# Timing of the spill of convolved and rotated q/k to DRAM, and its place relative to the attention loads

A Trainium2 kernel in Tile, reviewed for correctness before it was run.

## The reference

~~~python
import jax, jax.numpy as jnp
from jax import lax
import numpy as np
D_MODEL = 1024
BATCH = 1
SEQ = 1024
DEPTH = 2
D_INNER = 2 * D_MODEL
D_MLSTM = D_INNER // 2
D_RET = D_INNER - D_MLSTM
N_HEADS_MLSTM = 4
N_HEADS_RET = 4
HD_M = D_MLSTM // N_HEADS_MLSTM
HD_R = D_RET // N_HEADS_RET
CONV_K = 4
CHUNK = 64
EPS = 1e-6
ROPE_BASE = 10000.0
D_IN_PROJ = 5 * D_MLSTM + 2 * N_HEADS_MLSTM + 4 * D_RET
kernel_name = 'hybrid_mlstm_retention_parallel_heads'
def rmsnorm(x, g):
    xf = x.astype(jnp.float32)
    y = xf * lax.rsqrt(jnp.mean(xf * xf, axis=-1, keepdims=True) + EPS)
    return (y * g.astype(jnp.float32)).astype(x.dtype)
def head_layernorm(h, g, n_heads):
    B, S, W = h.shape
    hf = h.astype(jnp.float32).reshape(B, S, n_heads, W // n_heads)
    mu = jnp.mean(hf, axis=-1, keepdims=True)
    var = jnp.mean(jnp.square(hf - mu), axis=-1, keepdims=True)
    y = ((hf - mu) * lax.rsqrt(var + EPS)).reshape(B, S, W)
    return (y * g.astype(jnp.float32)).astype(h.dtype)
def causal_dwconv(x, w, b):
    S = x.shape[1]
    xp = jnp.pad(x, ((0, 0), (CONV_K - 1, 0), (0, 0)))
    y = xp[:, 0:S] * w[0]
    for t in range(1, CONV_K):
        y = y + xp[:, t:t + S] * w[t]
    return y + b
def split_cols(p):
    sizes = [D_MLSTM] * 5 + [N_HEADS_MLSTM] * 2 + [D_RET] * 4
    idx = np.cumsum(sizes)[:-1].tolist()
    return jnp.split(p, idx, axis=-1)
def to_chunks(t):
    B, S, H, d = t.shape
    return t.reshape(B, S // CHUNK, CHUNK, H, d).transpose(1, 0, 3, 2, 4)
def from_chunks(t):
    NC, B, H, L, d = t.shape
    return t.transpose(1, 0, 3, 2, 4).reshape(B, NC * L, H * d)
def gate_chunks(t):
    B, S, H = t.shape
    return t.reshape(B, S // CHUNK, CHUNK, H).transpose(1, 0, 3, 2)
def rotary(t, positions):
    d = t.shape[-1]
    inv_freq = 1.0 / (ROPE_BASE ** jnp.linspace(0.0, 1.0, d // 2, dtype=jnp.float32))
    ang = positions.astype(jnp.float32)[..., None] * inv_freq
    cos = jnp.cos(ang)[:, :, None, :].astype(t.dtype)
    sin = jnp.sin(ang)[:, :, None, :].astype(t.dtype)
    t1, t2 = jnp.split(t, 2, axis=-1)
    return jnp.concatenate([t1 * cos - t2 * sin, t2 * cos + t1 * sin], axis=-1)
def mlstm_chunkwise(q, k, v, i_pre, f_pre):
    B, S, H, d = q.shape
    k = k * (d ** -0.5)
    li = gate_chunks(i_pre.astype(jnp.float32))
    lf = gate_chunks(jax.nn.log_sigmoid(f_pre.astype(jnp.float32)))
    causal = jnp.tril(jnp.ones((CHUNK, CHUNK), dtype=bool))
    def step(carry, inp):
        C, n, m = carry
        qj, kj, vj, lij, lfj = inp
        b = jnp.cumsum(lfj, axis=-1)
        a = b + m[..., None]
        g = b[..., :, None] - b[..., None, :] + lij[..., None, :]
        g = jnp.where(causal, g, -jnp.inf)
        m_row = jnp.maximum(a, jnp.max(g, axis=-1))
        w_intra = jnp.exp(g - m_row[..., None])
        w_inter = jnp.exp(a - m_row)
        s = jnp.einsum('bhld,bhsd->bhls', qj, kj) * w_intra
        num = (jnp.einsum('bhls,bhsv->bhlv', s, vj)
               + w_inter[..., None] * jnp.einsum('bhvk,bhlk->bhlv', C, qj))
        den = jnp.sum(s, axis=-1) + w_inter * jnp.einsum('bhk,bhlk->bhl', n, qj)
        h = num / jnp.maximum(jnp.abs(den), jnp.exp(-m_row))[..., None]
        bL = b[..., -1]
        g_end = bL[..., None] - b + lij
        m_new = jnp.maximum(bL + m, jnp.max(g_end, axis=-1))
        w_end = jnp.exp(g_end - m_new[..., None])
        decay = jnp.exp(bL + m - m_new)
        C_new = decay[..., None, None] * C + jnp.einsum('bhs,bhsv,bhsk->bhvk', w_end, vj, kj)
        n_new = decay[..., None] * n + jnp.einsum('bhs,bhsk->bhk', w_end, kj)
        return (C_new, n_new, m_new), h.astype(q.dtype)
    init = (jnp.zeros((B, H, d, d), jnp.float32),
            jnp.zeros((B, H, d), jnp.float32),
            jnp.zeros((B, H), jnp.float32))
    _, hs = lax.scan(step, init, (to_chunks(q), to_chunks(k), to_chunks(v), li, lf))
    return from_chunks(hs)
def retention_chunkwise(q, k, v):
    B, S, H, d = q.shape
    k = k * (d ** -0.5)
    log_gamma = jnp.log(1.0 - 2.0 ** (-5.0 - jnp.arange(H, dtype=jnp.float32)))
    pos = jnp.arange(CHUNK, dtype=jnp.float32)
    diff = pos[:, None] - pos[None, :]
    Dmat = jnp.where(diff >= 0, jnp.exp(log_gamma[:, None, None] * jnp.maximum(diff, 0.0)), 0.0)
    xi = jnp.exp(log_gamma[:, None] * (pos + 1.0))
    zeta = jnp.exp(log_gamma[:, None] * (CHUNK - 1.0 - pos))
    g_chunk = jnp.exp(log_gamma * CHUNK)
    def step(R, inp):
        qj, kj, vj = inp
        s = jnp.einsum('bhld,bhsd->bhls', qj, kj) * Dmat
        o = (jnp.einsum('bhls,bhsv->bhlv', s, vj)
             + xi[..., None] * jnp.einsum('bhlk,bhkv->bhlv', qj, R))
        R_new = g_chunk[:, None, None] * R + jnp.einsum('bhsk,bhsv->bhkv', kj * zeta[..., None], vj)
        return R_new, o.astype(q.dtype)
    init = jnp.zeros((B, H, d, d), jnp.float32)
    _, os_ = lax.scan(step, init, (to_chunks(q), to_chunks(k), to_chunks(v)))
    return from_chunks(os_)
def setup_inputs(seed: int = 0) -> dict:
    key = jax.random.key(seed)
    ks = jax.random.split(key, 16)
    f32 = jnp.float32
    x = jax.random.normal(ks[0], (BATCH, SEQ, D_MODEL), f32)
    c = jax.random.normal(ks[1], (BATCH, D_MODEL), f32)
    offset = jax.random.randint(ks[2], (BATCH, 1), 0, 4096, dtype=jnp.int32)
    positions = offset + jnp.arange(SEQ, dtype=jnp.int32)[None, :]
    w_ada = jax.random.normal(ks[3], (DEPTH, D_MODEL, 3 * D_MODEL), f32) * (0.5 * D_MODEL ** -0.5)
    b_ada = jax.random.normal(ks[4], (DEPTH, 3 * D_MODEL), f32) * 0.02
    norm_g = 1.0 + 0.02 * jax.random.normal(ks[5], (DEPTH, D_MODEL), f32)
    w_in = jax.random.normal(ks[6], (DEPTH, D_MODEL, D_IN_PROJ), f32) * (D_MODEL ** -0.5)
    conv_w = jax.random.normal(ks[7], (DEPTH, CONV_K, 2 * D_MLSTM), f32) * (CONV_K ** -0.5)
    conv_b = jax.random.normal(ks[8], (DEPTH, 2 * D_MLSTM), f32) * 0.02
    b_igate = jax.random.normal(ks[9], (DEPTH, N_HEADS_MLSTM), f32) * 0.1
    b_fgate = (jnp.linspace(3.0, 6.0, N_HEADS_MLSTM, dtype=f32)[None, :]
               + 0.1 * jax.random.normal(ks[10], (DEPTH, N_HEADS_MLSTM), f32))
    gn_m = 1.0 + 0.02 * jax.random.normal(ks[11], (DEPTH, D_MLSTM), f32)
    gn_r = 1.0 + 0.02 * jax.random.normal(ks[12], (DEPTH, D_RET), f32)
    w_out = jax.random.normal(ks[13], (DEPTH, D_INNER, D_MODEL), f32) * (D_INNER ** -0.5)
    final_g = 1.0 + 0.02 * jax.random.normal(ks[14], (D_MODEL,), f32)
    return {'x': x, 'c': c, 'positions': positions, 'w_ada': w_ada, 'b_ada': b_ada,
            'norm_g': norm_g, 'w_in': w_in, 'conv_w': conv_w, 'conv_b': conv_b,
            'b_igate': b_igate, 'b_fgate': b_fgate, 'gn_m': gn_m, 'gn_r': gn_r,
            'w_out': w_out, 'final_g': final_g}
def reference(x, c, positions, w_ada, b_ada, norm_g, w_in, conv_w, conv_b,
              b_igate, b_fgate, gn_m, gn_r, w_out, final_g):
    B, S, _ = x.shape
    c_act = jax.nn.silu(c)
    for l in range(DEPTH):
        ada = c_act @ w_ada[l] + b_ada[l]
        shift, scale, gate = jnp.split(ada, 3, axis=-1)
        h = rmsnorm(x, norm_g[l]) * (1.0 + scale[:, None, :]) + shift[:, None, :]
        p = h @ w_in[l]
        mq, mk, mv, mo, mz, mi, mf, rq, rk, rv, rz = split_cols(p)
        qk = jax.nn.silu(causal_dwconv(jnp.concatenate([mq, mk], axis=-1), conv_w[l], conv_b[l]))
        mq_c, mk_c = jnp.split(qk, 2, axis=-1)
        cell = mlstm_chunkwise(mq_c.reshape(B, S, N_HEADS_MLSTM, HD_M),
                               mk_c.reshape(B, S, N_HEADS_MLSTM, HD_M),
                               mv.reshape(B, S, N_HEADS_MLSTM, HD_M),
                               mi + b_igate[l], mf + b_fgate[l])
        y_m = jax.nn.sigmoid(mo) * head_layernorm(cell, gn_m[l], N_HEADS_MLSTM) * jax.nn.silu(mz)
        rq_h = rotary(rq.reshape(B, S, N_HEADS_RET, HD_R), positions)
        rk_h = rotary(rk.reshape(B, S, N_HEADS_RET, HD_R), positions)
        ret = retention_chunkwise(rq_h, rk_h, rv.reshape(B, S, N_HEADS_RET, HD_R))
        y_r = head_layernorm(ret, gn_r[l], N_HEADS_RET) * jax.nn.silu(rz)
        y = jnp.concatenate([y_m, y_r], axis=-1) @ w_out[l]
        x = x + gate[:, None, :] * y
    return rmsnorm(x, final_g)
_drawn_inputs = setup_inputs
def setup_inputs(seed=0):
    import zlib
    import numpy as np
    out = dict(_drawn_inputs(seed))
    spreads = {}
    factors = {'norm_g': 6.316,
     'conv_b': 64.0,
     'b_igate': 200.0,
     'gn_m': 22.254,
     'gn_r': 8.0,
     'final_g': 24.489}
    for name, (base, spread) in spreads.items():
        noise = np.random.default_rng([zlib.crc32(name.encode()), seed]).standard_normal(out[name].shape)
        drawn = base * np.exp(spread * noise) if base else spread * noise
        out[name] = __import__('jax').numpy.asarray(drawn.astype(out[name].dtype))
    for name, factor in factors.items():
        out[name] = (out[name] * factor).astype(out[name].dtype)
    return out
~~~

## The kernel before

This version passed the check below.

Parts that the change does not touch are left out, as marked.

~~~python
import math
from contextlib import ExitStack
import numpy as np
import concourse.bass as bass
import concourse.tile as tile
from concourse import mybir
from concourse.masks import make_identity
from concourse._compat import with_exitstack
F32 = mybir.dt.float32
F32R = mybir.dt.float32r
I32 = mybir.dt.int32
AF = mybir.ActivationFunctionType
ALU = mybir.AluOpType
PSUM = bass.MemoryType.PSUM
DRAM = bass.MemoryType.DRAM
P = 128
D = 1024
T = 1024
DEPTH = 2
HD = 256
NH = 4
KT = D // P
HALF = 512
CH = 256
NCH = T // CH
EPS = 1e-6
OFF_MQ, OFF_MK, OFF_MV, OFF_MO, OFF_MZ, OFF_I = 0, 1024, 2048, 3072, 4096, 5120
OFF_RQ, OFF_RK, OFF_RV, OFF_RZ = 5128, 6152, 7176, 8200
MAG_Q = 1.5 * 2.0 ** 17
MAG_I = 1.5 * 2.0 ** 23
BIG = 1e30
NB = 59
NACC = 12
NW = 5
NR = 12
WHOLE = (0, 3)
# ... lines 37 to 40 left out
GAMMA = [1.0 - 2.0 ** (-5.0 - h) for h in range(NH)]
C_FREQ = 0
C_GS = 1
C_EPS = 9
C_KS = 17
N_CONST = 29
# ... lines 47 to 67 left out
def tile_hybrid_trunk(ctx, tc, x, xt, c, positions, w_ada, b_ada, norm_g, w_in, w_blk, w_val, conv_w, conv_b,
                      b_igate, b_fgate, gn_m, gn_r, w_out, final_g, consts, out):
    nc = tc.nc
    V, A, G, PE, Q = nc.vector, nc.scalar, nc.gpsimd, nc.tensor, nc.sync
    x = x[0]
    out = out[0]
    cst = ctx.enter_context(tc.tile_pool(name="cst", bufs=1))
    big = ctx.enter_context(tc.tile_pool(name="big", bufs=NB))
    wrk = ctx.enter_context(tc.tile_pool(name="wrk", bufs=2))
    dpool = ctx.enter_context(tc.tile_pool(name="dram", bufs=1, space=DRAM))
    pp = ctx.enter_context(tc.tile_pool(name="pp", bufs=4, space=PSUM))
    pa = ctx.enter_context(tc.tile_pool(name="pa", bufs=4, space=PSUM))
# ... lines 80 to 83 left out
    def bt(dt=F32, n=512):
        return big.tile([P, n], dt, tag="b", name=nm("b"))
    def wt(tag, n, bufs, dt=F32):
        t = wrk.tile([P, 516 if tag == "acc" else n], dt, tag=tag, bufs=bufs, name=nm(tag))
        return t[:, 0:n] if tag == "acc" else t
    def ps_a():
        return pa.tile([P, 512], F32, tag="a", name=nm("pa"))
    def ps_x():
        return pp.tile([P, 512], F32, tag="x", bufs=2, name=nm("px"))
    def ps_z():
        return pp.tile([P, 512], F32, tag="z", bufs=2, name=nm("pz"))
# ... lines 95 to 100 left out
    planned = [False]
    def late(ins):
        if planned[0]:
            tc.keep_in_program_order(ins)
        return ins
    class Later:
        def __getattr__(self, name):
            call = getattr(nc.vector, name)
            return lambda *a, **k: late(call(*a, **k))
    clock = [0]
    pending = []
    def launch(gen, delay=0, last=0):
        uid[0] += 1
        pending.append([clock[0] + delay, uid[0] + last * 1000000, gen])
    def tick():
        clock[0] += 1
        while True:
            due = [p for p in pending if p[0] <= clock[0]]
            if not due:
                return
            p = min(due, key=lambda q: (q[0], q[1]))
            try:
                p[0] = clock[0] + next(p[2])
            except StopIteration:
                pending.remove(p)
    def begin(gen):
        launch(gen, next(gen), 1)
    def drain():
        while pending:
# ... lines 130 to 137 left out
    ident = cst.tile([P, P], F32, tag="ident", name="ident")
    make_identity(nc, ident)
    ones = cst.tile([P, 1], F32, tag="ones", name="ones")
    V.memset(ones, 1.0)
    mhalf = cst.tile([P, 4], F32, tag="mhalf", name="mhalf")
    V.memset(mhalf, -0.5)
    rmask = cst.tile([P, 384], F32, tag="rmask", name="rmask")
    V.memset(rmask, 1.0)
    ones_r = cst.tile([P, P], F32R, tag="ones_r", name="ones_r")
# ... lines 147 to 149 left out
    kc = cst.tile([P, N_CONST], F32, tag="kc", name="kc")
    Q.dma_start(kc, consts)
    xdr = [dpool.tile([D, HALF], F32, name=f"xdr{i}") for i in range(2)]
    ndr = [[[dpool.tile([8, 32, HALF], F32, name=f"ndr{l}_{h}_{i}") for i in range(2)] for h in range(8)]
           for l in range(DEPTH)]
    gdr = [[[[dpool.tile([P, HALF], F32, name=f"gdr{l}_{h}_{m}_{i}") for i in range(2)] for m in range(2)]
            for h in range(8)] for l in range(DEPTH)]
    kdr = [[[dpool.tile([HD, HALF], F32, name=f"kdr{l}_{h}_{i}") for i in range(2)] for h in range(8)]
           for l in range(DEPTH)]
    qdr, kfr = ([[[dpool.tile([HD, HALF], F32, name=f"{n}{l}_{h}_{i}") for i in range(2)] for h in range(8)]
                 for l in range(DEPTH)] for n in ("qdr", "kfr"))
    vdr = [[[dpool.tile([2 * CH, HD], F32, name=f"vdr{l}_{h}_{j}") for j in range(NCH)] for h in range(8)]
           for l in range(DEPTH)]
    gbd = [dpool.tile([P, HALF], F32, name=f"gbd{i}") for i in range(2)]
    mdr = [dpool.tile([NH, T], F32, name=f"mdr{l}") for l in range(DEPTH)]
    ring = [cst.tile([P, 4 * 258], F32R, tag=f"ring{i}", name=f"ring{i}") for i in range(2)]
# ... lines 166 to 168 left out
    gsh = [cst.tile([P, 2, KT], F32, tag=f"gsh{l}", name=f"gsh{l}") for l in range(DEPTH)]
# ... lines 170 to 174 left out
    def load_head_rows(l):
# ... lines 176 to 180 left out
        bg = cst.tile([P, 1], F32, tag=f"bg{l}", name=f"bg{l}")
# ... lines 182 to 184 left out
    def ada_cols(l, rows):
        cl = cst.tile([P, P], F32, tag=f"cols{l}", name=f"cols{l}")
# ... lines 187 to 207 left out
    cact = cst.tile([P, KT], F32, tag="cact", name="cact")
    cth = cst.tile([P, KT], F32, tag="cth", name="cth")
# ... lines 210 to 235 left out
    def ada_sums(l, g, acc, pt):
        for which in range(2):
            for i in range(2):
                PE.matmul(pt[:, 4 * g + 2 * which + i:4 * g + 2 * which + i + 1],
                          acc[:, which * 256 + i * P:which * 256 + (i + 1) * P], ones, start=True, stop=True)
    def ada_rows(l, c0, accs):
        acc = wt("acc", 512, NACC)
        accs.append(acc)
        for k in range(KT):
# ... lines 245 to 247 left out
            if k == 0:
                late(V.tensor_scalar(acc, raw, cact[:, 0:1], None, ALU.mult))
            else:
                late(V.scalar_tensor_tensor(acc, raw, cact[:, k:k + 1], acc, ALU.mult, ALU.add))
    def ada_columns_later(l):
        cl = cols[l][0]
        for half in range(2):
            k = 4 * half
            for which in range(2):
                accs = []
                yield from ada_rows(l, which * D + half * 512, accs)
                yield 1
                pt = ps_a()
                for i in range(4):
                    PE.matmul(pt[:, i:i + 1], accs[0][:, i * P:(i + 1) * P], ones, start=True, stop=True)
                yield 1
                if which:
                    t1 = wt("sm1", 4, 2)
                    V.scalar_tensor_tensor(t1, pt[:, 0:4], 1.0, cl[:, 112 + k:116 + k], ALU.add, ALU.add)
# ... lines 267 to 269 left out
    def gate_rows(l):
        for half in range(2):
            accs = []
            yield from ada_rows(l, 2 * D + half * 512, accs)
            brow = wt("acc", 512, NACC)
            Q.dma_start(brow[0:1, :], b_ada[l, 2 * D + half * 512:2 * D + (half + 1) * 512].unsqueeze(0))
# ... lines 276 to 290 left out
    def adaptive(l, gcol, gb):
        if l + 1 < DEPTH:
            yield from ada_columns_later(l + 1)
            yield from gate_cols(l, gcol)
        else:
            yield from gate_rows(l)
    def gate_cols(l, gcol):
        for half in range(2):
            accs = []
            yield from ada_rows(l, 2 * D + half * 512, accs)
            yield 2
            pt = ps_a()
# ... lines 303 to 361 left out
    rdr = [[dpool.tile([P, HALF], F32, name=f"rdr{i}{j}") for i in range(2)] for j in range(2)]
    def rotary_tables():
        V = Later()
# ... lines 365 to 368 left out
        for n in range(4):
# ... lines 370 to 389 left out
            parts = ((1, 0.0, tmp), (0, 0.25, a1))
            for which, sh, dst in parts:
                if sh:
                    V.tensor_scalar(turn, turn, sh, None, ALU.add)
# ... lines 394 to 396 left out
                V.tensor_scalar(dst, dst, 0.49999994, -0.49999994, ALU.min, ALU.max)
            for which, sh, dst in parts:
                Q.dma_start(rdr[which][i][:, cs], dst)
            yield 1
    def gate_raw(l):
# ... lines 402 to 405 left out
    def gate_weights(gr):
# ... lines 407 to 409 left out
        for w in w3:
            late(A.activation(w[:, :, 4:32], ones.unsqueeze(1).to_broadcast([P, KT, 28]), AF.Copy, scale=0.0))
        for a, b in ((0, 4), (32, 0)):
            late(A.copy(w3[0][:, :, a:a + 4], gr3[:, :, b:b + 4]))
            late(V.tensor_tensor(w3[1][:, :, a:a + 4], gr3[:, :, b:b + 4], f(w3[0][:, :, a:a + 4]), ALU.subtract))
        return wg
    def gate_units(wg, hT, pgs):
# ... lines 417 to 422 left out
    def gate_chain(l, pgs, gt):
        V = Later()
        bg = cols[l][1]
        COL = wt("COL", 8 * 16, 1)
# ... lines 427 to 446 left out
        for half in range(2):
# ... lines 448 to 451 left out
            V.tensor_tensor(lf[0:4], lf[0:4], lfq[0:4], ALU.subtract)
            bq, br = e, wt("zt", 512, 1) if half else wt("n", 512, 1)
            yield 1
            V.tensor_tensor_scan(bq[0:4], on4[0:4], lfq[0:4], prev.get("bq", 0.0), ALU.mult, ALU.add)
# ... lines 456 to 484 left out
        ME = wt("ME", 32, 1)
# ... lines 486 to 510 left out
    def gate_z(src, g, sign=1.0):
        th = wt("acc", 512, NACC)
        A.activation(th, src, AF.Tanh, scale=0.5 * sign)
        V.scalar_tensor_tensor(g, th, 1.0, src, ALU.add, ALU.mult)
    def gate_o(src, g, store, sign=1.0):
        th = wt("acc", 512, NACC)
        A.activation(th, src, AF.Tanh, scale=0.5 * sign)
        V.scalar_tensor_tensor(g, th, 1.0, g, ALU.add, ALU.mult)
        late(Q.dma_start(store, g))
    def z_evac(res, m):
        def evac(half, pz):
            res[m][half] = wt("acc", 512, NACC)
            gate_z(pz, res[m][half])
        return evac
    def o_evac(res, m, store):
        def evac(half, po):
            gate_o(po, res[m][half], store[m][half])
        return evac
    def zcol(hg, m):
# ... lines 530 to 559 left out
    POOL_LOW = ("S1", "S3", "a22")
    PRODUCT = {"a11": ("X", "11"), "S1": ("Z", "U1"), "S2": ("X", "U2"), "a12": ("Y", "21"), "S4": ("Z", "22"),
               "S3": ("X", "U3"), "a22": ("X", "U4")}
    VNAMES = ("a12", "a11", "S2", "S1", "S3", "a22", "S4")
# ... lines 564 to 574 left out
    class Feeder:
        def __init__(self, now, jobs, slots):
# ... lines 577 to 580 left out
            for j, add in enumerate(jobs):
                add(self, j, at[j])
            self.events.sort(key=lambda e: e[0])
            self.run()
        def run(self):
# ... lines 586 to 592 left out
        def quad(self, blk, at, u):
            raw, r, h = {}, {}, {}
            a11, a12, a21, a22 = blk[0][0], blk[0][1], blk[1][0], blk[1][1]
            def ev(t, fn, *args):
                self.events.append((t, lambda: fn(*args)))
            def load(n, src):
                raw[n] = ring_load(src)
# ... lines 600 to 628 left out
    def pair_forms(l, cols2):
        def add(feed, j, at):
            blk = [[w_block(l, c, kh) for kh in range(2)] for c in cols2]
            r, h = feed.quad(blk, at, 1)
            feed.forms.update({(j, n): lambda n=n: tiles4(h[n], r[n]) for n in at})
        return add
    def vpair_forms(l, heads):
        def add(feed, j, at):
            got = [feed.quad([[w_val[l, h, kh * 2 + kp] for kh in range(2)] for h in heads], at, 2)
                   for kp in range(2)]
            feed.forms.update({(j, n): lambda n=n: [(h[n][:, a * HD:(a + 1) * HD], r[n][:, a * HD:(a + 1) * HD])
                                                    for r, h in got for a in range(2)] for n in at})
        return add
    def pair_product(F, done, loose=False, conv=False):
        bank, keep, full = {}, {}, {}
        def halo(n, pt):
            if conv:
                V.tensor_copy(full[n][:, 0:3], pt[:, HALF - 3:HALF])
        def product(n, part, w):
# ... lines 648 to 653 left out
            with tc.high_priority():
# ... lines 655 to 658 left out
                elif n == "a12":
                    c = keep["a11"] if loose else bank["Y"]
                    V.tensor_tensor(c, bank["Y"], keep["a11"], ALU.add)
                    halo("S2", c)
                    done(0, 0, c)
                elif n == "S3":
                    V.tensor_tensor(keep["S1"], bank["X"], keep["S1"], ALU.add)
                    done(1, 1, full["S1"] if conv else keep["S1"])
                elif n == "S4":
                    V.tensor_tensor(keep["S2"], bank["Z"], keep["S2"], ALU.add)
                    done(0, 1, full["S2"] if conv else keep["S2"])
                else:
                    halo("S1", bank["X"])
                    done(1, 0, bank["X"])
        return product
    def vpair_product(l, F, heads):
        banks, keeps = [{}, {}], [{}, {}]
        def store(part, i, half, src):
            vH, vL = (wt("acc", 512, NACC, F32R) for _ in range(2))
            A.activation(vH, src, AF.Copy, scale=-1.0 if i else 1.0)
            yield 1
            if i:
                V.scalar_tensor_tensor(vL, src, -1.0, f(vH), ALU.mult, ALU.subtract)
            else:
                V.tensor_tensor(vL, src, f(vH), ALU.subtract)
            yield 1
            dst = vdr[l][heads[i]][half * 2 + part].rearrange("(i t p) c -> i p t c", i=2, p=P)
            for o, v in zip(dst, (vH, vL)):
                late(Q.dma_start(o, f(v).rearrange("p (t c) -> p t c", t=2)))
        def product(n, part, w):
            b, form = PRODUCT[n]
            bank, keep = banks[part], keeps[part]
            new = b not in bank
            if new:
                bank[b] = ps_x() if b == "X" else ps_z()
            for t in range(2):
                ts = slice((2 * part + t) * P, (2 * part + t + 1) * P)
                for k in range(4):
                    h = F[form][k]
                    mm3(bank[b][:, t * HD:(t + 1) * HD], (h[0][:, ts], h[1][:, ts]), w[k],
                        new and k == t == 0, k == 3 and t == 1, b != "Y")
            if n == "a12":
                return
            with tc.high_priority():
                if n == "a11":
                    c = wt("acc", 512, NACC)
                    A.copy(c, bank["X"])
                    V.tensor_tensor(c, bank["Y"], c, ALU.add)
                    launch(store(part, 0, 0, c))
                elif n in ("S1", "S2"):
                    keep[n] = wt("acc", 512, NACC)
                    A.copy(keep[n], bank[b])
                elif n == "S3":
                    V.tensor_tensor(keep["S1"], bank["X"], keep["S1"], ALU.add)
                    launch(store(part, 1, 1, keep["S1"]))
                elif n == "S4":
                    V.tensor_tensor(keep["S2"], bank["Z"], keep["S2"], ALU.add)
                    launch(store(part, 0, 1, keep["S2"]))
                else:
                    launch(store(part, 1, 0, bank["X"]))
        return product
    def z_gate(src, g, sign, store=None):
        th = wt("acc", 512, NACC)
        A.activation(th, src, AF.Tanh, scale=0.5 * sign)
        yield 1
        V.scalar_tensor_tensor(g, th, 1.0, src, ALU.add, ALU.mult)
        if store is not None:
            yield 1
            late(Q.dma_start(store, g))
    def o_gate(src, g, store, sign, wait=0):
        th = wt("acc", 512, NACC)
        A.activation(th, src, AF.Tanh, scale=0.5 * sign)
        yield 1 + wait
        V.scalar_tensor_tensor(g, th, 1.0, g, ALU.add, ALU.mult)
        yield 1
        late(Q.dma_start(store, g))
    def z_done(store):
        def done(m, half, src):
            launch(z_gate(src, wt("acc", 512, NACC), -1.0 if m else 1.0, store[m][half]))
        return done
    def zo_done(store):
        g, got = {}, {}
        def done(o, half, src):
            got[o, half] = src
            if not o:
                g[half] = wt("acc", 512, NACC)
                launch(z_gate(src, g[half], 1.0))
            if (1 - o, half) in got:
                launch(o_gate(got[1, half], g[half], store[half], -1.0, 1 - o))
        return done
    def split_to(dst, src, eng=G):
        A.copy(dst[0], src)
        eng.tensor_tensor(dst[1], src, f(dst[0]), ALU.subtract)
    def conv_chain(l, hg, which, m, half, pt):
        cl = cols[l][0]
        ct = which * 8 + hg * 2 + m
        acc = wt("acc", 512, NACC)
        o = 3 * half
        A.activation(acc, pt[:, o:o + HALF], AF.Identity, bias=cl[:, 8 + ct:9 + ct], scale=cl[:, 72 + ct:73 + ct])
        yield 1
        for d in range(1, 4):
            wcol = cl[:, 24 + 16 * (3 - d) + ct:25 + 16 * (3 - d) + ct]
            e = 0 if half else d
            V.scalar_tensor_tensor(acc[:, e:], pt[:, o + e - d:o + HALF - d], wcol, acc[:, e:], ALU.mult, ALU.add)
        yield 1
        th = wt("acc", 512, NACC)
        A.activation(th, acc, AF.Tanh, scale=0.5)
        yield 1
        V.scalar_tensor_tensor(acc, th, 1.0, acc, ALU.add, ALU.mult)
        yield 1
        spill(acc, l, hg, which, m, half)
    def k_store(src, l, hg, m, half):
        zt = wt("acc", 512, NACC)
        n = HALF - half * CH
        a = n // P
        V.transpose(zt[:, 0:n].rearrange("p (b a c) -> p a b c", a=a, c=32),
                    src[:, 0:n].rearrange("p (a b c) -> p a b c", a=a, c=32))
        late(Q.dma_start(kdr[l][hg][half][m * P:(m + 1) * P, 0:n], zt[:, 0:n]))
    def k_load(l, hg, j):
        half = j // 2
        a = 2 if half else 4
        kr = wt("acc", 512, NACC)
        src = kdr[l][hg][half].rearrange("(b i) t -> i b t", i=32)
        for tb in range(4):
            o = tb * a * 32 + (j % 2) * 64
            Q.dma_start(kr[tb * 32:(tb + 1) * 32, :].rearrange("i (b c) -> i b c", c=64), src[:, :, o:o + 64])
        return kr
    def k_split(kr, hg, j, kt, gt):
        h, ml = hg % 4, hg < 4
        k3 = kr.rearrange("p (b t c) -> p t b c", t=2, c=32)
        kH, kL = bt(F32R), bt(F32R)
        kt[j] = (kH.rearrange("p (a b) -> p a b", a=2), kL.rearrange("p (a b) -> p a b", a=2))
        for tt in range(2):
            if ml:
                s = gt["we"][:, h, 2 * j + tt:2 * j + tt + 1]
            else:
                e = C_KS + 3 * h + (tt if j in WHOLE else 2)
                s = kc[:, e:e + 1]
            dH, dL = (x[:, tt, :].rearrange("p (b c) -> p b c", c=32) for x in kt[j])
            late(A.activation(dH, k3[:, tt], AF.Copy, scale=s))
            late(V.scalar_tensor_tensor(dL, k3[:, tt], s, f(dH), ALU.mult, ALU.subtract))
    def spill(src, l, hg, which, m, half):
        dst = (kfr if which else qdr)[l][hg][half].rearrange("(a p) t -> a p t", p=P)
        if which:
            k_store(src, l, hg, m, half)
        late(Q.dma_start(dst[m], src))
    def conv_done(l, hg, which):
        late_one = []
        def one(m, half, src, delay=0):
            launch(conv_chain(l, hg, which, m, half, src), delay)
        def done(m, half, src):
            if m and half:
                late_one.append(src)
                return
            one(m, half, src)
            if m:
                one(1, 1, late_one[0], 1)
        return done
    def rot_done(l, hg, which, cosT, sinT):
        got = {}
        def chain(half):
            p0, n1 = got[0, half], got[1, half]
            for m, (one, two, op) in enumerate(((cosT, sinT, ALU.add), (sinT, cosT, ALU.subtract))):
                s, a = wt("acc", 512, NACC), wt("acc", 512, NACC)
                V.tensor_tensor(a, n1, two[half], ALU.mult)
                V.tensor_tensor(s, p0, one[half], ALU.mult)
                V.tensor_tensor(s, s, a, op)
                yield 1
                spill(s, l, hg, which, m, half)
        def done(m, half, src):
            got[m, half] = src
            if (1 - m, half) in got:
                launch(chain(half), 1 - half)
        return done
    def load_rotary(rot):
        for which in range(2):
            for i in range(2):
                t = wt("dm", 512, 2) if which == 0 else wt("nd", 516, 1) if i == 0 else bt()
                Q.dma_start(t[:, 0:HALF], rdr[which][i])
                A.activation(t[:, 0:HALF], t[:, 0:HALF], AF.Sin, scale=2.0 * math.pi)
                rot[which].append(t[:, 0:HALF])
    busy = [False]
    TABLE = ("q0 k0 d0 t0", "", "v0", "Q0 K0 m0 d1", "s0 k1", "S0", "m1 q1 K1", "v1", "Q1", "V001 t1", "S1 k2 q2", "U01",
             "s1 d2 K2", "v2 Q2", "V10 U2 m2", "S2", "t2 d3", "V11 U3 k3", "s2 q3", "v3 K3", "Q3 m3", "V20 U4",
             "S3", "", "V21 U5", "", "", "", "V30", "V31", "")
    RELEASE = 22
    def attention(l, hg, gt):
        h, ml = hg % 4, hg < 4
        W = HD + 2 if ml else HD
        sds = [None] * NCH
        nrm = [None] * NCH
        st = {"state": None, "cf": None}
        qs, kx, kt, vs = ([None] * NCH for _ in range(4))
        raws = {}
        def load_qk(what, j):
            if j < NCH:
                raw = raws[what, j] = wt("acc", 512, NACC)
                dr = kfr if what == "k" else qdr
                Q.dma_start(raw.rearrange("p (a t) -> p a t", a=2),
                            dr[l][hg][j // 2].rearrange("(a p) t -> p a t", p=P)[:, :, (j % 2) * CH:(j % 2 + 1) * CH])
        def split_qk(what, j):
            if j < NCH:
                raw = raws.pop((what, j))
                t = wt("q", 1024, 2, F32R) if what == "q" else wt("kc", 1024, 1, F32R)
                (kx if what == "k" else qs)[j] = t
                split_to((t[:, 0:512], t[:, 512:1024]), raw)
        def load_v(j):
            if j < NCH:
                r = ring3[taken[0] % 2]
                taken[0] += 1
                Q.dma_start(f(r[:, :, 0:HD]), vdr[l][hg][j].rearrange("(a p) c -> p a c", p=P))
                vs[j] = (r[:, 0:2], r[:, 2:4])
        dms = {}
        def dm_load(j):
            if ml and j < NCH:
                dm = dms[j] = wt("dm", 512, 2)[:, 0:384]
                Q.dma_start(dm[:, 0:256], mdr[l][h:h + 1, j * CH:(j + 1) * CH].to_broadcast([P, CH]))
                if j in WHOLE:
                    Q.dma_start(dm[:, 256:384], mdr[l][h:h + 1, j * CH + P:(j + 1) * CH].to_broadcast([P, P]))
        def dm_make(j):
            if ml and j < NCH:
                dm = dms[j]
                for tt, (a, b) in enumerate(((0, 256), (256, 384)) if j in WHOLE else ((0, 128), (128, 256))):
                    late(G.affine_select(dm[:, a:b], dm[:, a:b], [[1, b - a]], ALU.is_ge, BIG, base=0, channel_multiplier=-1))
                    late(A.activation(dm[:, a:b], dm[:, a:b], AF.Exp, scale=-1.0, bias=gt["C4"][:, 2 * j + tt, 0, h:h + 1]))
        def piece(t, i, dt, a, n):
            o = i * 512 + dt * CH + a
            return t[:, o:o + n]
        def diagonal(pd, j, tt):
            for dt in range(2):
                qd = qs[j].rearrange("p (i m t) -> p i m t", i=2, m=2)[:, :, dt, tt * P:(tt + 1) * P]
                for i in range(2):
                    PE.matmul(pd, piece(kx[j], i, dt, tt * P, P), qd, start=dt == 0 and i == 0,
                              stop=dt == 1 and i == 1)
        def scores(j):
            dmat = dms.pop(j) if ml else rmask
            ps = ps_a()
            sd = wt("acc", 512, NACC)
            sc = [gt["eul4"][:, h, 2 * j + tt, 0:1] if ml else
                  kc[:, C_GS + 2 * h + place(2 * j + tt):C_GS + 2 * h + place(2 * j + tt) + 1] for tt in range(2)]
            if j in WHOLE:
                pd = ps[:, CH:2 * CH].rearrange("p (a b) -> p a b", a=2)
                for dt in range(2):
                    mm3(ps[:, 0:CH], [piece(kx[j], i, dt, 0, P) for i in range(2)],
                        [piece(qs[j], i, dt, 0, CH) for i in range(2)], dt == 0, dt == 1)
                diagonal(pd, j, 1)
                yield 1
                V.scalar_tensor_tensor(sd[:, 0:CH], ps[:, 0:CH], sc[0], dmat[:, 0:CH], ALU.mult, ALU.mult)
                V.scalar_tensor_tensor(sd[:, CH:2 * CH].rearrange("p (a b) -> p a b", a=2), pd, sc[1],
                                       dmat[:, CH:CH + P].unsqueeze(1).to_broadcast([P, 2, P]), ALU.mult, ALU.mult)
                V.tensor_tensor(sd[:, CH:CH + P], sd[:, CH:CH + P], sd[:, CH + P:2 * CH], ALU.add)
                n = CH + P
            else:
                p4, s4 = (x.rearrange("p (t a b) -> p t a b", t=2, a=2) for x in (ps, sd))
                for tt in range(2):
                    diagonal(p4[:, tt], j, tt)
                yield 1
                for tt in range(2):
                    m = dmat[:, tt * P:(tt + 1) * P] if ml else dmat[:, 0:P]
                    V.scalar_tensor_tensor(s4[:, tt], p4[:, tt], sc[tt], m.unsqueeze(1).to_broadcast([P, 2, P]),
                                           ALU.mult, ALU.mult)
                V.tensor_tensor(s4[:, :, 0], s4[:, :, 0], s4[:, :, 1], ALU.add)
                n = CH
            yield 1
            s2 = sds[j] = (wt("sH", 384, 1, F32R)[:, 0:n], wt("sL", 384, 1, F32R)[:, 0:n])
            if j in WHOLE:
                hi, lo, src = s2[0], s2[1], sd[:, 0:n]
            else:
                (hi, lo), src = [x.rearrange("p (t b) -> p t b", t=2) for x in s2], s4[:, :, 0]
            A.copy(hi, src)
            G.tensor_tensor(lo, src, f(hi), ALU.subtract)
        def update(tiles):
            j, first = tiles[0] // 2, tiles[0] == 0
            if first:
                st["cf"] = wt("cf", 516, 1).rearrange("p (a b) -> p a b", a=2)
            cf = st["cf"]
            cH, cL = wt("cH", 516, 1, F32R), wt("cL", 516, 1, F32R)
            new = (cH.rearrange("p (a b) -> p a b", a=2), cL.rearrange("p (a b) -> p a b", a=2))
            kk = kt[j]
# ... lines 938 to 953 left out
        def values(j, tts):
# ... lines 955 to 971 left out
            for tt in tts:
# ... lines 973 to 992 left out
                if ml:
                    if j > 0:
                        launch(gather(nd3[:, tt, 0:W], po[:, 0:W]), 1)
                    else:
                        A.copy(nd3[:, tt, 0:W], po[:, 0:W])
# ... lines 998 to 1000 left out
            if not ml:
                launch(normalise(j, tts, src), 1)
            elif tts[-1] == 1:
                launch(normalise(j, (0, 1), [nd3[:, tt, 0:HD] for tt in range(2)]), 1)
        def gather(nd, po):
            V.tensor_tensor(nd, po, nd, ALU.add)
            return
            yield
        def normalise(j, tts, src):
# ... lines 1010 to 1030 left out
            nmu = wt("nmu", 2, 2)[:, 0:n]
            late(V.scalar_tensor_tensor(nmu, mv3[:, a:b, 0], -1.0, rs, ALU.mult, ALU.mult))
            for i, tt in enumerate(tts):
                late(A.activation(nrm[j][:, tt, :], src[tt], AF.Identity, scale=rs[:, i:i + 1], bias=nmu[:, i:i + 1]))
            if tts[-1] == 1:
                yield 1
                yield from finish(j)
        def finish(j):
            half = j // 2
            z = wt("zt", 512, 1)
            late(V.transpose(z.rearrange("p (b t c) -> p t b c", b=8, c=32), nrm[j].rearrange("p a (b c) -> p a b c", c=32)))
            yield 1
            for tb in range(4):
                src = z[tb * 32:(tb + 1) * 32, :].rearrange("p (b t) -> p b t", b=8)
                o = tb * P + (j % 2) * 64
                late(Q.dma_start(ndr[l][hg][half][:, :, o:o + 64].rearrange("b j t -> j b t"), src))
        krs = {}
        def kt_load(j):
# ... lines 1049 to 1172 left out
    def residual_later(half, cc, ready):
        for tt in range(4):
            yield 2
            ready.append(residual_rows(half, cc, tt))
    def row_evac(gb, xnew, ss, done=None, ready=()):
        def evac(half, cc, tt, bank):
            xr = ready[tt] if done else residual_rows(half, cc, tt)
            tmp = wt("acc", 512, NACC)
            V.tensor_tensor(tmp, bank, gb[cc], ALU.mult)
            V.tensor_tensor(xr, xr, tmp, ALU.add)
            xnew[tt][cc] = xr
            if done and tt:
                done(tt - 1)
            A.activation(tmp, xr, AF.Square, accum_out=ss[:, tt, cc:cc + 1])
            if done:
                roots[tt] = final_root(ss, tt)
                if tt == 3:
                    done(tt)
        return evac
    def new_ss():
        return cst.tile([P, 8], F32, tag="ss", bufs=2, name=nm("ss")).rearrange("p (a b) -> p a b", a=4)
    def row_rstd(ss, tag, rows=(0, 1, 2, 3)):
        n = len(rows)
        s = cst.tile([P, 4], F32, tag=tag, bufs=2, name=nm("s"))[:, 0:n]
        V.tensor_tensor(s, ss[:, rows[0]:rows[-1] + 1, 0], ss[:, rows[0]:rows[-1] + 1, 1], ALU.add)
        rs = cst.tile([P, 4], F32, tag=tag + "r", bufs=2, name=nm("rs"))
# ... lines 1199 to 1201 left out
    def norm_later(l, xn, sq, hT, half, keep, gaps):
# ... lines 1203 to 1206 left out
        s = cst.tile([P, 4], F32, tag="nrm", bufs=2, name=nm("s"))
        rs = cst.tile([P, 4], F32, tag="nrmr", bufs=2, name=nm("rs"))
# ... lines 1209 to 1218 left out
        R = bt()
# ... lines 1220 to 1229 left out
    def final_scale(xn, rs, tt, half, fg):
        row = half * 4 + tt
        for cc in range(2):
            if cc:
                V.scalar_tensor_tensor(xn[tt][cc], xn[tt][cc], rs, fg[1], ALU.mult, ALU.mult)
            else:
                A.activation(xn[tt][cc], xn[tt][cc], AF.Copy, scale=rs)
            store = A if row == 7 and cc == 0 else Q
            store.dma_start(out[row * P:(row + 1) * P, cc * 512:(cc + 1) * 512], xn[tt][cc])
    roots = {}
    def final_root(ss, tt):
        s, rs = (cst.tile([P, 4], F32, tag=t, bufs=2, name=nm(t))[:, 0:1] for t in ("nrm", "nrmr"))
# ... lines 1242 to 1287 left out
    for l in range(DEPTH):
# ... lines 1289 to 1398 left out
        if l == 0:
            for r in ring3:
                late(A.activation(r[:, :, HD:HD + 2], ident[:, 0:8].rearrange("p (a c) -> p a c", a=4), AF.Copy,
                                  scale=0.0))
                late(A.copy(r[:, 0:2, HD:HD + 1], rmask[:, 254:256].unsqueeze(2)))
        F = {}
        launch(build_forms(hT, F))
        run_units(gate_units(wg, hT, pgs))
        launch(gate_chain(l, pgs, gt), 1)
        if l == 0:
            launch(rotary_tables(), 7)
            ada_cols(1, load_ada_rows(1))
            head_cols(1, load_head_rows(1))
# ... lines 1412 to 1418 left out
        def job_forms(job):
# ... lines 1420 to 1422 left out
            if what in "za":
                h = arg[0]
                c = (zcol(h, 0), zcol(h, 1)) if what == "z" else (zcol(h, arg[1]), ocol(h, arg[1]))
                return pair_forms(l, c)
            h, which = arg[0], what == "k"
            c = ((OFF_RK if which else OFF_RQ) if h > 3 else (OFF_MK if which else OFF_MQ)) + h % 4 * HD
            return pair_forms(l, (c, c + P))
        slots = slot_order([what for what, _ in jobs])
        feed = Feeder(-1, [job_forms(j) for j in jobs], slots)
        launch(adaptive(l, gcol, gb), 2 if l else 30)
        def job_product(what, arg):
            h = arg[0]
# ... lines 1435 to 1438 left out
            if what == "a":
                return pair_product(F, zo_done(gdr[l][h][arg[1]]))
            which = int(what == "k")
            if h == 4 and not which:
                load_rotary(rot)
            if h > 3:
                return pair_product(F, rot_done(l, h, which, *rot), True)
            return pair_product(F, conv_done(l, h, which), conv=True)
        going, forms, left = {}, {}, {}
        loads = OutLoads(l)
        for j, n, part in slots:
            left[j] = left.get(j, 0) + 1
        for j, n, part in slots:
# ... lines 1452 to 1463 left out
            if left[j] == 0 and jobs[j][0] == "k":
                launch(attention(l, jobs[j][1][0], gt), 4, 1)
        nhT = [[None, None] for _ in range(KT)]
        if l == DEPTH - 1:
# ... lines 1468 to 1476 left out
        for half in range(2):
            if l < DEPTH - 1:
# ... lines 1479 to 1482 left out
                run_units(out_units(l, half, 1, loads, evac, 2 if half else 0))
                launch(norm_later(l + 1, xn, sq, nhT, half, keep, (1, 2, 0) if half else (3, 3, 11)))
                continue
            xn = [[None, None] for _ in range(4)]
            ss = new_ss()
            run_units(out_units(l, half, 0, loads, row_evac(gb, xn, ss)))
            launch(gains_later(xn, fg))
            if half == 0:
                run_units(out_units(l, half, 1, loads, row_evac(gb, xn, ss)))
                launch(final_later(xn, ss, half, fg))
            else:
                ready = []
                launch(residual_later(1, 1, ready))
                last = row_evac(gb, xn, ss, lambda tt: final_scale(xn, roots[tt], tt, 1, fg), ready)
                run_units(out_units(l, half, 1, loads, last, 4))
        hT = nhT
_INS = ['x', 'xt', 'c', 'positions', 'w_ada', 'b_ada', 'norm_g', 'w_in', 'w_blk', 'w_val', 'conv_w', 'conv_b', 'b_igate', 'b_fgate',
        'gn_m', 'gn_r', 'w_out', 'final_g']
_OUTS = [((1, T, D), 'float32')]
def kernel(**inputs):
    import numpy as _np
    import concourse.bacc as _bacc
    from concourse.bass_utils import run_bass_kernel_spmd as _run
    nc = _bacc.Bacc("TRN2", target_bir_lowering=False, num_devices=1, dynamic_dma_scratch_size=1024)
    arrays, args = {}, []
# ... lines 1508 to 1512 left out
    for name in _INS:
        a = _np.ascontiguousarray(laid[name] if name in laid else inputs[name])
        arrays[f"in_{name}_dram"] = a
        args.append(nc.dram_tensor(f"in_{name}_dram", a.shape, mybir.dt.from_np(a.dtype), kind="ExternalInput").ap())
    a = shape_constants()
    arrays["in_consts_dram"] = a
    args.append(nc.dram_tensor("in_consts_dram", a.shape, mybir.dt.from_np(a.dtype), kind="ExternalInput").ap())
    for i, (shape, dtype) in enumerate(_OUTS):
        dt = mybir.dt.from_np(_np.dtype(dtype))
        args.append(nc.dram_tensor(f"out_{i}_dram", shape, dt, kind="ExternalOutput").ap())
# ... lines 1523 to 1528 left out
~~~

## The change

The change separates computing a spilled q or k tile from storing it. `spill` becomes a generator: it runs the 32x32 transpose of k at once, waits two ticks, then issues the stores to `kdr`, `kfr` and `qdr`. By then the data should be ready, so a store should not sit at the head of the sync queue and hold up loads behind it. The rotary chain launches the delayed stores as separate work so that its own pace is unchanged.

~~~diff
--- before.py
+++ after.py
@@ -765,16 +765,16 @@
         A.activation(th, acc, AF.Tanh, scale=0.5)
         yield 1
         V.scalar_tensor_tensor(acc, th, 1.0, acc, ALU.add, ALU.mult)
         yield 1
-        spill(acc, l, hg, which, m, half)
+        yield from spill(acc, l, hg, which, m, half)
     def k_store(src, l, hg, m, half):
         zt = wt("acc", 512, NACC)
         n = HALF - half * CH
         a = n // P
         V.transpose(zt[:, 0:n].rearrange("p (b a c) -> p a b c", a=a, c=32),
                     src[:, 0:n].rearrange("p (a b c) -> p a b c", a=a, c=32))
-        late(Q.dma_start(kdr[l][hg][half][m * P:(m + 1) * P, 0:n], zt[:, 0:n]))
+        return lambda: late(Q.dma_start(kdr[l][hg][half][m * P:(m + 1) * P, 0:n], zt[:, 0:n]))
     def k_load(l, hg, j):
         half = j // 2
         a = 2 if half else 4
         kr = wt("acc", 512, NACC)
@@ -798,10 +798,12 @@
             late(A.activation(dH, k3[:, tt], AF.Copy, scale=s))
             late(V.scalar_tensor_tensor(dL, k3[:, tt], s, f(dH), ALU.mult, ALU.subtract))
     def spill(src, l, hg, which, m, half):
         dst = (kfr if which else qdr)[l][hg][half].rearrange("(a p) t -> a p t", p=P)
+        store = k_store(src, l, hg, m, half) if which else None
+        yield 2
         if which:
-            k_store(src, l, hg, m, half)
+            store()
         late(Q.dma_start(dst[m], src))
     def conv_done(l, hg, which):
         late_one = []
         def one(m, half, src, delay=0):
@@ -823,9 +825,10 @@
                 V.tensor_tensor(a, n1, two[half], ALU.mult)
                 V.tensor_tensor(s, p0, one[half], ALU.mult)
                 V.tensor_tensor(s, s, a, op)
                 yield 1
-                spill(s, l, hg, which, m, half)
+                done = spill(s, l, hg, which, m, half)
+                launch(done, next(done))
         def done(m, half, src):
             got[m, half] = src
             if (1 - m, half) in got:
                 launch(chain(half), 1 - half)
~~~

## The check

The check is the build for the chip, then a run in the instruction-level simulator with its race detector on. The run must end, and the outputs must be finite and agree with the reference within bounds. The ways it can end:

A. it passes
B. a data race: two accesses to the same memory (SBUF, PSUM or DRAM) that nothing orders, a PSUM bank conflict among them
C. a semaphore race: a wait that different increments can meet, or an increment or clear that is not ordered with a wait and can change what the wait sees
D. deadlock or hang: instructions wait on each other for ever, whether the build finds the cycle, the simulator stops, or the run times out
E. NaN or inf turns up in an output or on the way
F. wrong values: finite, but they differ from the reference by more than the check allows
G. a read of memory that was never written or still holds another tile's data, or an access out of bounds
H. the build refuses the kernel: no space, an operand or instruction that the hardware rules do not allow, or a check of the builder such as low-precision accumulation
I. the chip stops the program with an error

## The review, before the run

**DRAM hand-off, the main risk.** `spill` is the producer of `kfr`, `kdr` and `qdr`. `load_qk` and `k_load` in `attention` are the consumers. Tile derives dependencies from the order in which the code issues accesses. A load issued before its store gets no read-after-write edge; the store is merely made to wait for the load. Issue order here comes from `tick()`, so ticks have to be counted.

The mLSTM k path starts with `conv_chain`, which has four `yield 1` before the spill. If its first step runs at tick C, the spill is reached at C+4. Formerly both stores were issued there. Now `yield 2` moves them to C+6.

The last pair product appears to be `a22`. `PRODUCT` lists it last, and `conv_done` holds the (1,1) chain until (1,0) arrives. So the (1,0) and (1,1) chains start at the end of the k job.

Attention starts with `launch(attention(l, jobs[j][1][0], gt), 4, 1)`. The 4 matches the four yields. The `last=1` adds 1000000 to the tie-break, so attention runs after a chain due on the same tick. If the omitted loop lines tick between product and launch, the old order was spill then attention, both at C+4, with no slack. If they tick elsewhere, the old version still needed attention's first loads no earlier than the spill.

Row 0 of `TABLE` is `"q0 k0 d0 t0"`. `k0` reads both 128-row halves of `kfr[l][hg][0]`, and `t0` reads all of `kdr[l][hg][0]` for chunk 0.
- The m=0 rows come from `a12`, at least three slots earlier, so they are stored by C+3 and are in time.
- The m=1 rows come from `a22`, so they are stored at C+6, two ticks after the C+4 load.

These DRAM tiles are separate per layer and head, so the missing rows have never been written and hold NaN. The NaN passes through `split_to` into `kx`, and through `k_split` into `kt`, then into scores and state. `busy` cannot help the first head, if no earlier attention holds it.

**Rotary heads.** `launch(chain(half), 1 - half)` spills half 0 about one and two ticks after it starts. The delayed stores then land near C+3 and C+4. At C+4 they have the smaller tie-break, so they precede attention. Half 1 is first read at row 10. Safe.

**q of mLSTM heads.** The q job ends before the k job, assuming the usual job order, so two more ticks are harmless.

**Generator mechanics.** `yield from spill` runs the whole generator in `conv_chain`. In `rot_done`, `next(done)` runs the transpose and returns 2, and `launch(done, 2)` resumes it. No store is dropped if `drain` empties `pending`. The `store` lambda binds its own call's `zt`, `n`, `m` and `half`.

**Slots.** `acc` has 12 slots. Two late k chains now hold `acc` and `zt` for two more ticks, four tiles in all. With three attention loads, two kept products, gate tiles and one ada accumulator, the program-order count reaches roughly 12 or 13. The stores are on the sync queue, so they can free slots while another engine waits. A cycle would need a blocked sync load ahead of a `late` store. This is possible but less likely.

**Races.** Tile still orders the SBUF tile reuse and the DRAM write-after-read. PSUM banks and semaphores are untouched. Arithmetic, shapes and dtypes are unchanged.

**Least trusted place:** `yield 2` in `spill` against the unchanged delay of 4 for attention. Only an extra wait of at least two ticks in the omitted attention code would save it. The symptom should be NaN, because the tile is partly written and no builder check need object.

Chances: A 20%, B 2%, C 1%, D 14%, E 36%, F 4%, G 21%, H 1%, I 1%.

Forecast: E

## The result

The version produced NaN or inf.

~~~text
NonfiniteError: kfr0_1_0_253 has 32768 nan elements, 50%
~~~

## The repair

A later version passed the same check. Against the failing version:

~~~diff
--- before.py
+++ after.py
@@ -794,19 +794,19 @@
             else:
                 e = C_KS + 3 * h + (tt if j in WHOLE else 2)
                 s = kc[:, e:e + 1]
             dH, dL = (x[:, tt, :].rearrange("p (b c) -> p b c", c=32) for x in kt[j])
             late(A.activation(dH, k3[:, tt], AF.Copy, scale=s))
             late(V.scalar_tensor_tensor(dL, k3[:, tt], s, f(dH), ALU.mult, ALU.subtract))
     def spill(src, l, hg, which, m, half):
         dst = (kfr if which else qdr)[l][hg][half].rearrange("(a p) t -> a p t", p=P)
         store = k_store(src, l, hg, m, half) if which else None
-        yield 2
+        yield 1
         if which:
             store()
         late(Q.dma_start(dst[m], src))
     def conv_done(l, hg, which):
         late_one = []
         def one(m, half, src, delay=0):
             launch(conv_chain(l, hg, which, m, half, src), delay)
         def done(m, half, src):
             if m and half:
@@ -1459,19 +1459,19 @@
                 forms[j] = feed.take(j, n)
             going[j](n, part, forms[j])
             tick()
             if sum(left.values()) == 5:
                 loads.fetch(2)
             elif sum(left.values()) == 3:
                 loads.make()
             left[j] -= 1
             if left[j] == 0 and jobs[j][0] == "k":
-                launch(attention(l, jobs[j][1][0], gt), 4, 1)
+                launch(attention(l, jobs[j][1][0], gt), 5, 1)
         nhT = [[None, None] for _ in range(KT)]
         if l == DEPTH - 1:
             fg = []
             for i in range(2):
                 gb.append(bt())
                 Q.dma_start(gb[i], gbd[i])
             for cc in range(2):
                 t = bt()
                 Q.dma_start(t, final_g[cc * 512:(cc + 1) * 512].unsqueeze(0).to_broadcast([P, 512]))
~~~

## Which parts matter

Each of these was run through the same check:

- only the part of the repair at lines 803 to 803 (from `yield 2`) of the failing version: produced NaN or inf, as before
- only the part of the repair at lines 1468 to 1468 (from `launch(attention(l, jobs[j][1][0], gt), 4, 1)`) of the failing version: produced NaN or inf, as before

## Why

The fault is in order of issue. `spill` now stops at `yield 2` before it stores, while attention, which loads the same DRAM tile, is still started by `launch(attention(l, jobs[j][1][0], gt), 4, 1)`.

Count the ticks at the end of an mLSTM k job. The loop calls `going[j](n, part, forms[j])`, then `tick()`, then tests `left[j] == 0`; the context lines of the repair show this order.
- The last product calls `done(1, 0, bank["X"])`. `conv_done` launches the (1,0) chain with delay 0 and the held (1,1) chain with delay 1.
- The following `tick()` raises the clock to T, and both chains take their first step there.
- Four `yield 1` bring the chains to `spill` at T+4.
- Attention is launched after that tick, at clock T with delay 4, so it is due at T+4.

In the passing version both met at T+4. `launch` adds 1000000 to attention's sort key through `last`, so the chains ran first and the stores were issued before the loads. The slack was zero. With `yield 2` the stores are issued at T+6, after attention has begun at T+4.

Tile takes dependencies from the order in which the code issues accesses. A load issued before the store gets no edge from it; the store is instead made to wait for the load. The wrong order is therefore fixed at build time, and no race is reported.

The message fits this load. `load_qk` reads `[:, :, (j % 2) * CH:(j % 2 + 1) * CH]` of a tile seen as `(a p) t`, which is 128 x 2 x 256 = 65536 elements. One row half, m=0 or m=1, is 128 x 256 = 32768, exactly 50%. `kfr0_1_0` is layer 0, head 1, half 0. The half stored last is m=1, fed by `a22`; the m=0 rows come from the earlier `a12`. `PRODUCT` lists `a22` last, though the lines that order the slots are left out.

The repair changes two numbers, and both are needed. Let S be the old store tick and A the old attention tick.
- Failing version: store at S+2, load at A.
- Only `yield 1`: store at S+1, load at A; still NaN.
- Only delay 5: store at S+2, load at A+1; still NaN.
- Both: store at S+1, load at A+1; passes.

The old version passed, so S was not later than A. Each half-repair failed, so S+1 was later than A. In whole ticks, S equals A, which agrees with the count above. The full repair restores the tie at T+5, again decided by `last`. It cures the order for this schedule, because the stores again come before the loads they feed, but it leaves no margin. By the same count, keeping `yield 2` with a delay of 6 would also put the stores before the loads (not run).

The rotary heads have nothing to do with the fault. Their half-0 stores land at T+3 and T+4 in the failing version, not after attention at T+4.

The evidence does not settle several points:
- why head 1 is named rather than head 0, since the job order is left out;
- whether the `t0` load of `kdr` was short of rows as well, which the count predicts;
- which row half was missing, since the message gives only a count.

## On a chip

By the code, yes: the load is issued before the store and the store is held behind it, so a chip would read whatever that DRAM held for half the rows and compute with wrong k values, perhaps finite ones. The NaN itself comes from the simulator's fill of unwritten memory; nothing shown says what a chip's DRAM would hold there.

## The review in hindsight

The review forecast E and named the cause. The deciding step was the count "The m=1 rows come from `a22`, so they are stored at C+6, two ticks after the C+4 load", set beside its remark that the old order was "both at C+4, with no slack". The half-repairs bear out that zero slack. Its clearance of the rotary heads by the same count agrees with the arithmetic.

Two details need a note. It expected the NaN to travel through `split_to` into `kx` and through `k_split` into `kt`; the message names `kfr0_1_0_253` itself, by its element count at a read of the DRAM tile. It also argued from the first head, that "`busy` cannot help the first head", whereas the message names head 1; the job order is left out, so whether that head runs first is not shown. Neither changes the cause. It gave G 21%; the fault is in substance a read of unwritten rows, but the check reports it as a nonfinite value.

## What to carry to other kernels

When a change delays a store inside a hand-made software pipeline, count the ticks from producer to store and from launch to first load, and compare them with the tie-break included. A tie that happens to work has no slack: here one extra tick on the store side alone was enough to bring NaN. Tile's dependencies follow issue order, so a load issued before its store is not made to wait for it. If one delay moves, check again every launch delay that was matched to it.
